# A change to a kernel

A Trainium2 kernel in raw Bass. Each change is traced through the code before it is run; then its result is given, and at the end why.

## The inputs

From the reference program:

~~~python
D_MODEL = 1024
BATCH = 1
SEQ = 256
DEPTH = 1
CONV_DIM = 512
CONV_WIDTH = 31
CONV_GROUPS = 8
N_HEADS = 8
HEAD_DIM = 64
ATTN_DIM = N_HEADS * HEAD_DIM
Q_BLOCK = 128
N_EXPERTS = 64
TOP_K = 8
N_GROUPS = 8
TOPK_GROUPS = 4
EXPERT_DIM = 256
SHARED_DIM = 256
ROUTED_SCALE = 2.5
TOKEN_CHUNK_MAX = 1024
EPS = 1e-6
OFF_CONV = 0
OFF_Q = OFF_CONV + 2 * CONV_DIM
OFF_K = OFF_Q + ATTN_DIM
OFF_V = OFF_K + ATTN_DIM
OFF_F = OFF_V + ATTN_DIM
OFF_GC = OFF_F + N_HEADS
OFF_GA = OFF_GC + D_MODEL
IN_COLS = OFF_GA + D_MODEL
kernel_name = "hybrid_conformer_fox_moe_block"
_drawn_inputs = setup_inputs
def setup_inputs(seed: int = 0) -> dict:
    key = jax.random.key(seed)
    ks = jax.random.split(key, 24)
    L, D = DEPTH, D_MODEL
    f32 = jnp.float32
    def nrm(k, shape, scale):
        return jax.random.normal(k, shape, f32) * scale
    return {
        "x": nrm(ks[0], (BATCH, SEQ, D), 1.0),
        "c": nrm(ks[1], (BATCH, D), 1.0),
        "w_ada": nrm(ks[2], (L, D, 6 * D), 0.1 * D ** -0.5),
        "b_ada": nrm(ks[3], (L, 6 * D), 0.02),
        "norm1_g": 1.0 + nrm(ks[4], (L, D), 0.02),
        "w_in": nrm(ks[5], (L, D, IN_COLS), D ** -0.5),
        "w_dw": nrm(ks[6], (L, CONV_WIDTH, CONV_DIM), CONV_WIDTH ** -0.5),
        "b_dw": nrm(ks[7], (L, CONV_DIM), 0.02),
        "conv_gn_g": 1.0 + nrm(ks[8], (L, CONV_DIM), 0.02),
        "conv_gn_b": nrm(ks[9], (L, CONV_DIM), 0.02),
        "w_conv_out": nrm(ks[10], (L, CONV_DIM, D), CONV_DIM ** -0.5),
        "q_norm_g": 1.0 + nrm(ks[11], (L, HEAD_DIM), 0.02),
        "k_norm_g": 1.0 + nrm(ks[12], (L, HEAD_DIM), 0.02),
        "b_forget": 2.0 + nrm(ks[13], (L, N_HEADS), 0.1),
        "w_attn_out": nrm(ks[14], (L, ATTN_DIM, D), ATTN_DIM ** -0.5),
        "w_out": nrm(ks[15], (L, D, D), D ** -0.5),
        "norm2_g": 1.0 + nrm(ks[16], (L, D), 0.02),
        "w_router": nrm(ks[17], (L, D, N_EXPERTS), D ** -0.5),
        "router_bias": nrm(ks[18], (L, N_EXPERTS), 0.01),
        "w_experts_gate_up": nrm(ks[19], (L, N_EXPERTS, D, 2 * EXPERT_DIM), D ** -0.5),
        "w_experts_down": nrm(ks[20], (L, N_EXPERTS, EXPERT_DIM, D), EXPERT_DIM ** -0.5),
        "w_shared_gate_up": nrm(ks[21], (L, D, 2 * SHARED_DIM), D ** -0.5),
        "w_shared_down": nrm(ks[22], (L, SHARED_DIM, D), SHARED_DIM ** -0.5),
    }
def setup_inputs(seed=0):
    import zlib
    import numpy as np
    out = dict(_drawn_inputs(seed))
    spreads = {}
    factors = {'b_ada': 3.036,
     'norm1_g': 8.0,
     'w_dw': 2.863,
     'b_dw': 8.0,
     'conv_gn_g': 8.0,
     'conv_gn_b': 8.0,
     'q_norm_g': 8.0,
     'k_norm_g': 8.0,
     'b_forget': 8.0,
     'w_attn_out': 3.801,
     'norm2_g': 8.0,
     'router_bias': 6.606}
    for name, (base, spread) in spreads.items():
        noise = np.random.default_rng([zlib.crc32(name.encode()), seed]).standard_normal(out[name].shape)
        drawn = base * np.exp(spread * noise) if base else spread * noise
        out[name] = __import__('jax').numpy.asarray(drawn.astype(out[name].dtype))
    for name, factor in factors.items():
        out[name] = (out[name] * factor).astype(out[name].dtype)
    return out
~~~

## The kernel

This version passes the check below. Parts that the changes do not touch are left out, as marked.

~~~python
import concourse.bass as bass
from concourse import mybir
from contextlib import ExitStack
def hybrid_conformer_fox_moe_block(
    nc, x, c, w_ada, b_ada, norm1_g, w_in, w_dw, b_dw, conv_gn_g, conv_gn_b, w_conv_out, q_norm_g,
    k_norm_g, b_forget, w_attn_out, w_out, norm2_g, w_router, router_bias, w_experts_gate_up,
    w_experts_down, w_shared_gate_up, w_shared_down, out,
):
    fp32, fp32r, i32 = mybir.dt.float32, mybir.dt.float32r, mybir.dt.int32
    ALU = mybir.AluOpType
    ACT = mybir.ActivationFunctionType
    AX = mybir.AxisListType.X
    PART = 128
    SEQ, D = x.shape[1], x.shape[2]
    TH = SEQ // PART
    KD = D // PART
    TAPS, CONV = w_dw.shape[1], w_dw.shape[2]
    KC = CONV // PART
    HEADS, HD = b_forget.shape[1], q_norm_g.shape[1]
# ... lines 20 to 23 left out
    OFF_F = OFF_Q + 3 * ATT
    OFF_G = OFF_F + HEADS
# ... lines 26 to 28 left out
    W = 512
# ... lines 30 to 33 left out
    SLOTW = GU + DN
    QW = GU // 4
    NBUF = 5
    BUFW = KD * W
# ... lines 38 to 40 left out
    with ctx:
        def sb(name, shape, dt=fp32):
            return ctx.enter_context(nc.sbuf_tensor(name, shape, dt))
        def sem(name):
            return ctx.enter_context(nc.semaphore(name))
        with nc.sbuf_tensor("ring", [PART, 4 * SLOTW], fp32) as ring:
# ... lines 47 to 49 left out
        with ExitStack() as early:
# ... lines 51 to 58 left out
            convc = sbe("convc", [PART, KC, TAPS + 3])
            qkg = sbe("qkg", [PART, 2])
            bf = sbe("bf", [HEADS, 1])
            sc = sbe("sc", [PART, KD])
# ... lines 63 to 69 left out
        work = sb("work", [PART, KD * PADDED])
        xs = sb("xs", [PART, TH, D])
# ... lines 72 to 76 left out
        ident = sb("ident", [PART, PART])
# ... lines 78 to 80 left out
        st2 = sb("st2", [PART, 16])
        wcol = sb("wcol", [PART, 1])
        def view(t, at, n, k=None):
            v = t[:, at:at + n]
            return v if k is None else v.rearrange("p (k n) -> p k n", k=k)
        TAIL = NBUF * BUFW
        h1T = view(work, 0, 2048, KD)
        gates = view(work, 2048, 4096, 2 * KD)
        upad = view(work, 6144, KC * 288, KC)
        gsig = view(work, 7296, 1024, KC)
        cacc = view(work, 8320, 1024, KC)
        sqb = view(work, 9344, 1024, KC)
        qk = view(work, 10368, 2048, 2 * KC)
        qksq = view(work, 12416, 2048, 2 * KC)
        v_sb = view(work, 14464, 1024, TH)
        oT = view(work, 15488, 1024, KC)
        router = view(work, 16512, KD * E, KD)
        small = view(work, 17024, 384)
        convrow = work[0:TAPS + 3, 0:CONV]
        qkrow = work[0:2, 512:640]
        crow = work[0:KD, 640:768]
        shift1, G1 = view(ring, TAIL, D), view(ring, TAIL + D, D)
        h1 = view(ring, TAIL + 2 * D, 2 * D, TH)
        gate1, shift2 = view(ring, TAIL, D), view(ring, TAIL + D, D)
# ... lines 105 to 110 stand in the diff
        zf = work[0:HEADS, 9344:9600]
        za = work[0:HEADS, 9600:9856]
        zl = work[0:HEADS, 9856:10112]
        cum = small[0:HEADS, 0:256]
        rs16 = sg[0:16, :]
        prob = view(work, 12416, 768, 2)
        probT = view(work, 13184, 768, 2)
        h2T = view(work, 10368, 2048, KD)
        shT = view(work, 2048, 512, 2)
        shg = view(work, 2560, 512, 2)
        r = {n: work[:, 3072 + 128 * i:3200 + 128 * i].rearrange("p (t e) -> p t e", t=TH)
             for i, n in enumerate(("z", "s", "b", "e", "pre", "m", "rep", "sel"))}
        rbias = work[:, 4096:4096 + E]
        top2 = work[:, 4160:4288].rearrange("p (t g e) -> p t g e", t=TH, g=GROUPS)
        gs = work[:, 4288:4304].rearrange("p (t g) -> p t g", t=TH)
        grank = work[:, 4304:4320].rearrange("p (t g) -> p t g", t=TH)
# ... lines 127 to 132 left out
        first = work[:, 4736:4800]
# ... lines 134 to 140 left out
        Emat = ring[0:E, TAIL:TAIL + SLOTS]
# ... lines 142 to 145 left out
        bank = [ctx.enter_context(nc.psum_tensor(f"bank{i}", [PART, W], fp32)) for i in range(8)]
        acc = bank[4:8]
        psU, psY, psM = bank[0], bank[1:3], bank[3]
        def cols(w, n):
# ... lines 150 to 166 stand in the diff
            return view(ring, (n % NBUF) * BUFW, k * m, k)
        def part(q):
            return (q * QW, QW) if q < 4 else (GU, DN)
        def w_raw(b, q):
            return view(raw, b * SLOTW + part(q)[0], part(q)[1])
        def w_hi(q):
            return view(split, part(q)[0] if q < 4 else 2 * GU, part(q)[1])
        def w_lo(q):
            return view(split, GU + part(q)[0] if q < 4 else 2 * GU + DN, part(q)[1])
        piece_in = [sem(f"piece_in{i}") for i in range(NBUF)]
        gu_in = [sem(f"gu_in{i}") for i in range(2)]
# ... lines 178 to 188 stand in the diff
        unit_done, unit_out_dve, unit_out_act, f_done = map(sem, (
            "unit_done", "unit_out_dve", "unit_out_act", "f_done"))
        qkstat, qkrstd, qkb_done, qk_ready = map(sem, (
            "qkstat", "qkrstd", "qkb_done", "qk_ready"))
        gsig_ready, u_ready, conv_step, f_step = map(sem, ("gsig_ready", "u_ready", "conv_step", "f_step"))
        zf_ready, lf_ready, aug_ready = map(sem, ("zf_ready", "lf_ready", "aug_ready"))
        s_done, max_done, exp_done, p_ready, pT_done, pT_out, o_done, o_out = map(sem, (
            "s_done", "max_done", "exp_done", "p_ready", "pT_done", "pT_out", "o_done", "o_out"))
        mean_done, dmu_ready, csq_ready, var_done, crstd, cb_done, yn_ready, cT_ready = map(sem, (
            "mean_done", "dmu_ready", "csq_ready", "var_done", "crstd", "cb_done", "yn_ready", "cT_ready"))
        yc_done, yc_out, ya_done, ya_out, merged, mo_done, x1_ready = map(sem, (
            "yc_done", "yc_out", "ya_done", "ya_out", "merged", "mo_done", "x1_ready"))
        h2_ready, h2T_ps, h2T_ready, logit_done, sgu_done, shg_ready, shT_ready = map(sem, (
            "h2_ready", "h2T_ps", "h2T_ready", "logit_done", "sgu_done", "shg_ready", "shT_ready"))
        z_ready, ez_ready, sel_out, rank_done, ecol_out, ecum_done, tabs_ps_in, tabs_ps, slotT_ps, slotT_out = map(sem, (
            "z_ready", "ez_ready", "sel_out", "rank_done", "ecol_out", "ecum_done", "tabs_ps_in", "tabs_ps",
            "slotT_ps", "slotT_out"))
        E_ready, m1_done, SS_ready, gather_ps, gather_out_act, gather_out_dve, tabs_ready = map(sem, (
            "E_ready", "m1_done", "SS_ready", "gather_ps", "gather_out_act", "gather_out_dve", "tabs_ready"))
        gu_hi, gu_lo, dn_hi, dn_lo, gu_used, h2r_hi, h2r_lo = map(sem, (
            "gu_hi", "gu_lo", "dn_hi", "dn_lo", "gu_used", "h2r_hi", "h2r_lo"))
        hT_hi, hT_lo, silu_done, act_ready, t_done, aT_hi, aT_lo, si_ready, sit_done, st_ready = map(sem, (
            "hT_hi", "hT_lo", "silu_done", "act_ready", "t_done", "aT_hi", "aT_lo", "si_ready", "sit_done", "st_ready"))
        down_done, y_hi, y_lo, shared_done, all_done, fin = map(sem, (
            "down_done", "y_hi", "y_lo", "shared_done", "all_done", "fin"))
        ADA_B = [1, 2, 3, 4]
# ... lines 215 to 225 stand in the diff
                    sp.wait_ge(*users[n - NBUF])
                    sp.wait_ge(piece_in[n % NBUF], 16 * (n // NBUF))
                sp.dma_start(piece(n), pieces[n]).then_inc(piece_in[n % NBUF], 16)
                if n == 0:
                    sp.dma_start(xs[:, :, :], x[0].rearrange("(t p) d -> p t d", p=PART)).then_inc(x_in, 16)
            def load_item(i, b, wait=False):
                e = sp.value_load(tab[0:1, bass.ds(i + (1 + ITEMS), 1)], min_val=0, max_val=E - 1)
                if wait:
                    sp.wait_ge(gu_lo, i * 4 - 4)
                sp.dma_start(view(raw, b * SLOTW, GU, KD), w_experts_gate_up[0, bass.ds(e, 1), :, :].rearrange(
                    "o (k p) n -> p (o k) n", p=PART)).then_inc(gu_in[b], 16)
                if wait:
                    sp.wait_ge(dn_lo, i - 1)
                sp.dma_start(view(raw, b * SLOTW + GU, DN, KF), w_experts_down[0, bass.ds(e, 1), :, :].rearrange(
                    "o (k p) n -> p (o k) n", p=PART)).then_inc(dn_in[b], 16)
            sp.wait_ge(*users[AOUT])
            sp.wait_ge(*users[SHGU])
            sp.wait_ge(*users[SHD])
            sp.wait_ge(tabs_ready, 1)
# ... lines 245 to 250 left out
            for t in range(TH):
                for n in range(2):
                    sp.wait_ge(fin, t * 2 + n + 1)
                    sp.dma_start(out[0, t * PART:(t + 1) * PART, n * W:(n + 1) * W],
                                 xs[:, t, n * W:(n + 1) * W]).then_inc(out_done, 16)
            sp.wait_ge(out_done, 16 * TH * 2)
        @block.gpsimd
        def _(pool):
            chain = [0]
            def link(ins):
                chain[0] += 1
                ins.then_inc(pool_chain, 1)
                pool.wait_ge(pool_chain, chain[0])
# ... lines 264 to 280 left out
            pool.memset(upad[:, :, 0:TAPS - 1], 0.0).then_inc(upad_zero, 1)
# ... lines 282 to 293 left out
            link(pool.memset(misc[:, :], 0.0))
            for t, rows in ((AU, 32), (BU, 0)):
                for par in range(2):
                    a = t[64 * par + rows:64 * par + rows + HEADS, :, :]
# ... lines 298 to 303 stand in the diff
            pool.wait_ge(iota_ready, 1)
            pool.wait_ge(SS_ready, 8)
            pool.wait_ge(tabs_ready, 1)
            pool.memset(hs[:, :, SLOTS:PADDED], 0.0).then_inc(pad_ready, 1)
            more = pool.value_load(tab[0:1, 0:1], min_val=1, max_val=ITEMS // 2 - 1)
            with pool.Fori(0, more + 1) as g:
# ... lines 310 to 312 left out
        @block.scalar
        def _(a):
            chain = [0]
            def link(ins):
# ... lines 317 to 338 stand in the diff
            a.wait_ge(sqrt_in, 1)
            a.activation(st2[:, 4:6], st2[:, 2:4], ACT.Sqrt).then_inc(sqrt_out, 1)
            for i in range(4):
# ... lines 342 to 348 stand in the diff
                ps = bank[UNIT_B[u % 4]]
                ps2 = ps[:, :].rearrange("p (k n) -> p k n", k=2)
                if kind == "g":
                    a.wait_ge(ada_done, 4)
                    ins = a.activation(gsig[:, 2 * u:2 * u + 2, :], ps2, ACT.Sigmoid)
                elif kind in "qk":
# ... lines 355 to 380 stand in the diff
                    a.wait_ge(pT_done, h - 1)
                ps = bank[S_B[h % 2]]
                a.activation(prob[:, h % 2, 0:PART], ps[:, 0:PART], ACT.Exp, bias=st2[:, 6:7] if h % 2 == 0 else st2[:, 10:11],
                             accum_out=st2[:, 8:9] if h % 2 == 0 else st2[:, 12:13])
                a.activation(prob[:, h % 2, PART:3 * PART], ps[:, PART:3 * PART], ACT.Exp,
# ... lines 386 to 392 stand in the diff
            a.activation(sqb, gsig, ACT.Square).then_inc(csq_ready, 1)
            a.wait_ge(crstd, 1)
            a.activation(rs16[0:8, :], rs16[0:8, :], ACT.Sqrt).then_inc(crstd, 1)
            for k in range(KC):
                a.wait_ge(yn_ready, k // 2 + 1)
                a.activation(cacc[:, k, :], sqb[:, k, :], ACT.Silu, scale=convc[:, k, TAPS + 1:TAPS + 2],
                             bias=convc[:, k, TAPS + 2:TAPS + 3]).then_inc(cT_ready, 1)
            for t in range(TH):
                a.wait_ge(x1_ready, 2 * t + 2)
                a.activation(h2[:, t, :], xs[:, t, :], ACT.Square, accum_out=st2[:, t:t + 1]).then_inc(ss_ready, 1)
            a.dma_start(rbias, router_bias.broadcast_to([PART, E])).then_inc(rb_in, 16)
            a.wait_ge(sqrt_in, 2)
            a.activation(st2[:, 4:6], st2[:, 2:4], ACT.Sqrt).then_inc(sqrt_out, 1)
            for i in range(4):
                a.wait_ge(h2T_ps, i + 1)
                a.activation(h2T[:, 2 * i:2 * i + 2, :], bank[i][:, :].rearrange("p (k n) -> p k n", k=2),
                             ACT.Copy).then_inc(h2T_ready, 1)
            a.wait_ge(z_ready, 1)
            a.activation(r["e"], r["z"], ACT.Exp, scale=-1.0).then_inc(ez_ready, 1)
            a.wait_ge(sgu_done, 1)
            a.activation(shg[:, :, :], bank[1][:, :].rearrange("p (k n) -> p k n", k=2), ACT.Silu).then_inc(shg_ready, 1)
            a.wait_ge(h2_ready, TH)
            a.wait_ge(mo_done, 4)
            a.activation(h2r[:, 0], h2, ACT.Copy).then_inc(h2r_hi, 1)
            def hi(i, b, q):
                if q < 4:
                    a.activation(w_hi(q), w_raw(b, q), ACT.Copy).then_inc(gu_hi, 1)
                else:
                    a.activation(w_hi(q), w_raw(b, q), ACT.Copy).then_inc(dn_hi, 1)
            for i in range(0, 4 * KD, 2):
# ... lines 423 to 425 left out
                a.activation(hs[:, i % KD, (i // KD) * W:(i // KD) * W + W], bank[0][:, :], ACT.Copy).then_inc(gather_out_act, 1)
# ... lines 427 to 434 left out
            def next_input(i):
                p = a.value_load(tab[0:1, bass.ds(i + 1, 1)], min_val=0, max_val=SLOTS)
                a.activation(hT2[:, 0], hs[:, :, bass.ds(p, PART)], ACT.Copy).then_inc(hT_hi, 1)
# ... lines 438 to 441 left out
            def item(i, g, b, last):
# ... lines 443 to 449 left out
                a.activation(sg[:, :], psU[:, 0:F], ACT.Silu).then_inc(silu_done, 1)
# ... lines 451 to 453 left out
                a.activation(aT2[:, 0], psM[:, 0:F].rearrange("p (k n) -> p k n", k=KF), ACT.Copy).then_inc(aT_hi, 1)
# ... lines 455 to 459 left out
                for n in range(2):
                    a.activation(y2[:, 0, n * W:(n + 1) * W], psY[n][:, :], ACT.Copy, scale=wcol[:, 0:1]).then_inc(y_hi, 1)
# ... lines 462 to 464 left out
            with a.Fori(0, more) as g:
# ... lines 466 to 469 left out
        @block.vector
        def _(v):
            chain = [0]
            def link(ins):
# ... lines 474 to 483 stand in the diff
                v.wait_ge(sqrt_out, n)
                link(v.reciprocal(st2[:, 6:8], st2[:, 4:6]))
                link(v.tensor_tensor(st2[:, 8:10], st2[:, 6:8], st2[:, 6:8], ALU.mult))
                link(v.tensor_tensor(st2[:, 8:10], st2[:, 8:10], st2[:, 2:4], ALU.mult))
                link(v.tensor_scalar(st2[:, 8:10], st2[:, 8:10], -0.5, 1.5, ALU.mult, ALU.add))
                link(v.tensor_tensor(st2[:, 14:16], st2[:, 6:8], st2[:, 8:10], ALU.mult))
            v.wait_ge(ss_ready, TH)
            rstd()
            def ada_sum(j, n, ks):
                w = piece(n)
                for k in ks:
                    if k == 0:
                        v.wait_ge(piece_in[n % NBUF], 16 * (n // NBUF + 1))
                        if j >= 2:
                            v.wait_ge(ada_done, j - 1)
                        ins = v.tensor_scalar(adac[:, j % 2, :], w[:, 0, :], sc[:, 0:1], None, ALU.mult)
                    else:
                        ins = v.scalar_tensor_tensor(adac[:, j % 2, :], w[:, k, :], sc[:, k:k + 1], adac[:, j % 2, :],
                                                     ALU.mult, ALU.add)
                    if k < KD - 1:
# ... lines 504 to 511 stand in the diff
                if j < 2:
                    v.tensor_copy(dst, bank[ADA_B[j]][:, :]).then_inc(ada1_out, 1)
                else:
                    v.wait_ge(n1_in, 16)
                    v.scalar_tensor_tensor(dst, bank[ADA_B[j]][:, :], 1.0, dst, ALU.add, ALU.mult).then_inc(ada1_out, 1)
            rstd2(1)
            v.wait_ge(ada1_out, 4)
            for t in range(TH):
                link(v.scalar_tensor_tensor(h1[:, t, :], xs[:, t, :], st2[:, 14 + t:15 + t], G1, ALU.mult, ALU.mult))
                v.tensor_tensor(h1[:, t, :], h1[:, t, :], shift1, ALU.add).then_inc(h1_ready, 1)
            v.wait_ge(upad_zero, 1)
            for u in (2, 3):
                v.wait_ge(unit_done, u + 1)
                v.wait_ge(unit_out_act, u - 1)
                k = 2 * (u - 2)
                v.tensor_tensor(upad[:, k:k + 2, TAPS - 1:TAPS - 1 + SEQ],
                                bank[UNIT_B[u % 4]][:, :].rearrange("p (k n) -> p k n", k=2),
                                gsig[:, k:k + 2, :], ALU.mult).then_inc(unit_out_dve, 1)
            v.wait_ge(rows_out, 1)
            v.wait_ge(unit_out_dve, 2)
# ... lines 532 to 544 stand in the diff
                v.wait_ge(qkb_done, i + 1)
                v.scalar_tensor_tensor(qk[:, 2 * i:2 * i + 2, :], qk[:, 2 * i:2 * i + 2, :],
                                       qkg[:, i // 2:i // 2 + 1],
                                       bank[UNIT_B[i % 4]][:, :].rearrange("p (k n) -> p k n", k=2),
                                       ALU.mult, ALU.mult).then_inc(qk_ready, 1)
            v.wait_ge(lf_ready, 1)
            link(v.tensor_scalar(za, zf, 0.0, None, ALU.min))
            link(v.tensor_tensor(zl, za, zl, ALU.subtract))
# ... lines 553 to 560 left out
            def head_max(h):
# ... lines 562 to 564 left out
                v.tensor_reduce(st2[:, o:o + 1], ps[:, 0:PART], AX, ALU.max, negate=True).then_inc(max_done, 1)
                v.tensor_reduce(st2[:, o + 1:o + 2], ps[:, PART:3 * PART], AX, ALU.max, negate=True).then_inc(max_done, 1)
            def head_norm(h):
# ... lines 568 to 570 left out
                v.tensor_scalar(prob[:, h % 2, 0:PART], prob[:, h % 2, 0:PART], st2[:, o:o + 1], None, ALU.mult)
                v.tensor_scalar(prob[:, h % 2, PART:3 * PART], prob[:, h % 2, PART:3 * PART], st2[:, o + 1:o + 2],
                                None, ALU.mult).then_inc(p_ready, 1)
            def head_pT(h):
                v.wait_ge(pT_done, h + 1)
                if h >= 2:
                    v.wait_ge(o_done, h - 1)
                v.tensor_copy(probT[:, h % 2, :], bank[PT_B[h % 2]][:, 0:3 * PART]).then_inc(pT_out, 1)
# ... lines 579 to 597 stand in the diff
                v.tensor_tensor(gsig[:, 2 * i:2 * i + 2, :], cacc[:, 2 * i:2 * i + 2, :],
                                bank[6 + i][:, :].rearrange("p (k n) -> p k n", k=2), ALU.subtract).then_inc(dmu_ready, 1)
            v.wait_ge(var_done, 1)
            v.tensor_scalar(rs16[0:8, :], bank[0][0:8, 0:SEQ], EPS, None, ALU.add).then_inc(crstd, 1)
            v.wait_ge(crstd, 2)
            v.reciprocal(rs16[0:8, :], rs16[0:8, :]).then_inc(crstd, 1)
            for i in range(2):
                v.wait_ge(cb_done, i + 1)
                v.tensor_tensor(sqb[:, 2 * i:2 * i + 2, :], gsig[:, 2 * i:2 * i + 2, :],
# ... lines 607 to 616 stand in the diff
                v.tensor_tensor(g, g, gates[:, KD + 2 * i:KD + 2 * i + 2, :], ALU.add).then_inc(merged, 1)
            v.wait_ge(ada2_out, 8)
            for t in range(TH):
                for n in range(2):
                    i = 2 * t + n
                    v.wait_ge(mo_done, i + 1)
                    link(v.tensor_tensor(cacc[:, 0:2, :].rearrange("p k n -> p (k n)"), bank[i][:, :],
                                         gate1[:, n * W:(n + 1) * W], ALU.mult))
                    v.tensor_tensor(xs[:, t, n * W:(n + 1) * W], xs[:, t, n * W:(n + 1) * W],
                                    cacc[:, 0:2, :].rearrange("p k n -> p (k n)"), ALU.add).then_inc(x1_ready, 1)
# ... lines 627 to 629 left out
            v.wait_ge(ss_ready, 2 * TH)
            rstd()
            rstd2(2)
            for t in range(TH):
                link(v.scalar_tensor_tensor(h2[:, t, :], xs[:, t, :], st2[:, 14 + t:15 + t], G2, ALU.mult, ALU.mult))
                v.tensor_tensor(h2[:, t, :], h2[:, t, :], shift2, ALU.add).then_inc(h2_ready, 1)
# ... lines 636 to 687 left out
            v.tensor_scalar(slotm[:, :, :], slotm[:, :, :], -1.0, None, ALU.add).then_inc(slotT_out, 1)
# ... lines 689 to 691 left out
            v.tensor_tensor(ecol[:, 1:2], ecol2[:, 0:1], ecol2[:, 1:2], ALU.add).then_inc(ecol_out, 1)
# ... lines 693 to 705 left out
            v.scalar_tensor_tensor(jt[:, 2, :], jt[:, 0, :], ecum[:, 0:1], jt[:, 1, :], ALU.add, ALU.mult).then_inc(tabs_ps_in, 1)
# ... lines 707 to 726 left out
            v.tensor_tensor(h2r[:, 1], h2, h2r[:, 0].bitcast(fp32), ALU.subtract).then_inc(h2r_lo, 1)
# ... lines 728 to 735 left out
            for q in range(4):
                if q < 3:
                    select(q + 1)
                for i in range(KD * q + 1, KD * (q + 1), 2):
                    v.wait_ge(gather_ps, i + 1)
                    v.tensor_copy(hs[:, i % KD, q * W:(q + 1) * W], bank[1][:, :]).then_inc(gather_out_dve, 1)
            v.wait_ge(gather_ps, 4 * KD)
            v.tensor_scalar(ST[:, :], iota[:, 0:SEQ], 0.0, None, ALU.mult).then_inc(st_ready, 1)
# ... lines 744 to 765 left out
            def item(i, b, last):
# ... lines 767 to 778 left out
                v.reduce_sum(wcol[:, 0:1], psU[:, 0:SEQ], AX).then_inc(st_ready, 1)
# ... lines 780 to 784 left out
                for n in range(2):
                    v.wait_ge(y_hi, i * 2 + n + 1)
                    v.scalar_tensor_tensor(y2[:, 1, n * W:(n + 1) * W], psY[n][:, :], wcol[:, 0:1],
                                           y2[:, 0, n * W:(n + 1) * W].bitcast(fp32), ALU.mult, ALU.subtract).then_inc(y_lo, 1)
# ... lines 789 to 794 left out
            for t in range(TH):
                for n in range(2):
                    link(v.tensor_tensor(iota[:, 0:W], acc[2 * t + n][:, :], gate2[:, n * W:(n + 1) * W], ALU.mult))
                    xo = xs[:, t, n * W:(n + 1) * W]
                    v.tensor_tensor(xo, xo, iota[:, 0:W], ALU.add).then_inc(fin, 1)
                    v.wait_ge(fin, 2 * t + n + 1)
        @block.tensor
        def _(pe):
            mm, tr = nc.tensor.matmul, nc.tensor.transpose
            def arrived(n):
# ... lines 805 to 818 stand in the diff
                   stop=True).then_inc(ada_done, 1)
# ... lines 820 to 825 stand in the diff
                        if i == 0 and kk == 0:
                            pe.wait_ge(h1_ready, TH)
                            pe.wait_ge(rows_out, 1)
                        k = 2 * i + kk
                        ins = tr(bank[H1T_B[i]][:, kk * SEQ + t * PART:kk * SEQ + (t + 1) * PART],
                                 h1[:, t, k * PART:(k + 1) * PART], ident[:, :])
# ... lines 832 to 873 stand in the diff
                ins.then_inc(qkb_done, 1)
            def scores(h):
                b, base, j = bank[S_B[h % 2]], 64 * (h % 2), h // 2
                if h >= 2:
                    pe.wait_ge(exp_done, h - 1)
                for q, o, keys in ((0, 0, PART), (1, PART, SEQ)):
                    qs = slice(q * PART, (q + 1) * PART)
                    mm(b[:, o:o + keys], qk[base:base + HD, j, qs], qk[base:base + HD, KC + j, 0:keys], start=True, stop=False)
# ... lines 882 to 884 left out
            def transposes(h):
# ... lines 886 to 888 left out
                for i in range(3):
                    o = (0, 1, 2)[i] * PART
                    ins = tr(bank[PT_B[h % 2]][:, o:o + PART], prob[:, h % 2, o:o + PART], ident[:, :])
                ins.then_inc(pT_done, 1)
# ... lines 893 to 901 stand in the diff
                   start=False, stop=True).then_inc(o_done, 1)
            pe.wait_ge(qk_ready, 4)
            pe.wait_ge(aug_ready, 1)
            scores(0)
# ... lines 906 to 918 stand in the diff
                ins.then_inc(mean_done, 1)
            pe.wait_ge(csq_ready, 1)
            pe.wait_ge(exp_done, HEADS)
            for k in range(KC):
                ins = mm(bank[0][0:8, 0:SEQ], headsum[:, k, 0:8], sqb[:, k, :], start=(k == 0), stop=(k == KC - 1))
            ins.then_inc(var_done, 1)
            w = arrived(COUT)
            wa = arrived(AOUT)
            pe.wait_ge(o_out, 4)
# ... lines 928 to 944 left out
            pe.wait_ge(cT_ready, KC)
# ... lines 946 to 992 left out
            mm(bank[3][0:E, 256:258], before[0:E, 0:E], ecol, start=True, stop=True).then_inc(ecum_done, 1)
            pe.wait_ge(tabs_ps_in, 1)
            mm(bank[3][0:1, 0:ITEMS], ones[0:E, 0:1], jt[:, 2, :], start=True, stop=True)
            mm(bank[3][0:1, ITEMS:2 * ITEMS], enum[:, :], jt[:, 1, :], start=True, stop=True).then_inc(tabs_ps, 1)
# ... lines 997 to 1040 left out
            def item(i):
# ... lines 1042 to 1064 left out
                for n in range(2):
                    cols = slice(n * W, (n + 1) * W)
# ... lines 1067 to 1096 left out
~~~

## The check

Each version is built for the chip and then run in the instruction-level simulator with its race detector on. The run must end, and the outputs must be finite and agree with the reference within bounds. A version can fail by a data race, a semaphore race, a deadlock, NaN or inf, wrong values, a read of memory that it has not written, or a refusal by the build. The simulator fills memory that was never written with NaN and refuses most reads of bytes that still belong to an earlier tile. The race detector takes semaphore waits and drains, with what follows from them, as order. Queue order serves between TensorE's matmuls and transposes, except in the row-tile case below; on another engine it does not order a compute instruction's write after an earlier compute instruction's read, whatever the distance. It also counts as data races, when nothing orders them, two engines on one PSUM bank and 32-partition quadrant, reads included; two matmuls from different row tiles of one tiling mode into one bank and quadrant; and two Pool instructions in which different Q7 cores both read or both write the same 16 partitions, the cores being counted from each operand's start partition. A wait on an engine's compute instruction covers its earlier compute instructions. Most reads of SBUF or PSUM bytes last written under another tensor's name are refused, padding included.

## Change 1, to the kernel above

~~~diff
--- before.py
+++ after.py
@@ -105,6 +105,7 @@
         h2 = view(ring, TAIL + 2 * D, 2 * D, TH)
         G2, n2g = view(work, 0, D), view(work, D, D)
         bada = view(iota, 0, 1536, 3)
+        adat = ring[:, TAIL + 2 * D:TAIL + 2 * D + W]
         adac = view(work, 7296, 2 * W, 2)
         AU = view(misc, 0, 1024, KC)
         BU = view(misc, 1024, 1024, KC)
@@ -150,17 +151,19 @@
             return w[0, :, n:n + W].rearrange("(k p) n -> p k n", p=PART)
         pieces = [cols(w_ada, W * j) for j in range(4)]
         pieces += [cols(w_in, n) for n in (CONV, 0, OFF_Q, OFF_Q + ATT, OFF_Q + 2 * ATT)]
-        pieces += [cols(w_in, OFF_G + W * j) for j in range(4)]
-        pieces += [cols(w_ada, W * j) for j in range(4, 12)]
+        for j in range(4):
+            pieces += [cols(w_in, OFF_G + W * j), cols(w_ada, W * (4 + 2 * j)), cols(w_ada, W * (5 + 2 * j))]
         pieces += [w_conv_out[0].rearrange("(k p) n -> p k n", p=PART),
                    w_attn_out[0].rearrange("(k p) n -> p k n", p=PART)]
         pieces += [cols(w_out, 0), cols(w_out, W), cols(w_shared_gate_up, 0),
                    w_shared_down[0].rearrange("(k p) n -> p k n", p=PART)]
-        (ADA1, INP, ADA2, COUT, AOUT, WOUT, SHGU, SHD) = (0, 4, 13, 21, 22, 23, 25, 26)
+        (ADA1, INP, GATEP, COUT, AOUT, WOUT, SHGU, SHD) = (0, 4, 9, 21, 22, 23, 25, 26)
+        ADA2 = [GATEP + 3 * (j // 2) + 1 + j % 2 for j in range(8)]
         def used_by():
             users = [(adac_ready, j + 1) for j in range(4)]
-            users += [(unit_done, 2 * j + 2) for j in range(9)]
-            users += [(adac_ready, j + 1) for j in range(4, 12)]
+            users += [(unit_done, 2 * j + 2) for j in range(5)]
+            for j in range(4):
+                users += [(unit_done, 2 * (5 + j) + 2), (adac_ready, 5 + j), (adac_pool, j + 1)]
             return users + [(yc_done, 4), (ya_done, 4), (mo_done, 3), (mo_done, 4), (sgu_done, 2), (shared_done, 1)]
         def piece(n):
             k, m = pieces[n].shape[1:]
@@ -178,11 +181,12 @@
         dn_in = [sem(f"dn_in{i}") for i in range(2)]
         x_in, row_in, n1_in, n2_in, bada_in, wf_in, bf_in, rw_in, rb_in, out_done = map(sem, (
             "x_in", "row_in", "n1_in", "n2_in", "bada_in", "wf_in", "bf_in", "rw_in", "rb_in", "out_done"))
-        upad_zero = sem("upad_zero")
+        upad_zero, gates_ready = sem("upad_zero"), sem("gates_ready")
         cst, pool_chain, sel_ready, aug_zero, iota_ready, pad_ready = map(sem, (
             "cst", "pool_chain", "sel_ready", "aug_zero", "iota_ready", "pad_ready"))
         dve_chain, act_chain = sem("dve_chain"), sem("act_chain")
-        rowsT, rows_out, sc_ready, adac_ready = map(sem, ("rowsT", "rows_out", "sc_ready", "adac_ready"))
+        rowsT, rows_out, sc_ready, adac_ready, adac_pool, cT_in, c_in = map(sem, (
+            "rowsT", "rows_out", "sc_ready", "adac_ready", "adac_pool", "cT_in", "c_in"))
         ada_done, ada1_out, ada2_out = map(sem, ("ada_done", "ada1_out", "ada2_out"))
         ss_ready, sqrt_in, sqrt_out, h1_ready, h1T_ps, h1T_ready = map(sem, (
             "ss_ready", "sqrt_in", "sqrt_out", "h1_ready", "h1T_ps", "h1T_ready"))
@@ -215,11 +219,11 @@
         H1T_B = [5, 6, 7, 0]
         UNIT_B = [1, 2, 3, 4]
         UNITS = ["g", "g", "a", "a", "q", "q", "k", "k", "v", "v"] + ["m"] * 8
-        S_B, PT_B, O_B = [0, 1], [2, 3], [4, 5]
+        S_B, PT_B, O_B, ADA2_B, M_B = [0, 1], [2, 3], 4, 5, [6, 7]
         block = ctx.enter_context(nc.Block())
         @block.sync
         def _(sp):
-            sp.dma_start(crow, c[0].rearrange("(k p) -> k p", p=PART)).then_inc(row_in, 16)
+            sp.dma_start(crow, c[0].rearrange("(k p) -> k p", p=PART)).then_inc(c_in, 16)
             users = used_by()
             for n in range(len(pieces)):
                 if n >= NBUF:
@@ -298,6 +302,21 @@
                     pool.affine_select(out=a, in_=a, compare_op=ALU.not_equal, fill=1.0, base=-par,
                                        pattern=[[-2, KC], [0, SEQ]], channel_multiplier=1).then_inc(aug_zero, 1)
                     pool.wait_ge(aug_zero, (1 if t is BU else 0) * 2 + par + 1)
+            pool.wait_ge(sc_ready, 1)
+            pool.wait_ge(h1T_ps, 4)
+            for j in range(1, 8, 2):
+                n = ADA2[j]
+                w = piece(n)
+                pool.wait_ge(piece_in[n % NBUF], 16 * (n // NBUF + 1))
+                pool.wait_ge(ada_done, 4 + j - 1)
+                link(pool.tensor_scalar(adac[:, 1, :], w[:, 0, :], sc[:, 0:1], None, ALU.mult))
+                for k in range(1, KD):
+                    link(pool.tensor_scalar(adat, w[:, k, :], sc[:, k:k + 1], None, ALU.mult))
+                    ins = pool.tensor_tensor(adac[:, 1, :], adac[:, 1, :], adat, ALU.add)
+                    if k < KD - 1:
+                        link(ins)
+                ins.then_inc(adac_pool, 1)
+                pool.wait_ge(adac_pool, j // 2 + 1)
             pool.wait_ge(ada_done, 12)
             pool.iota(iota[:, :], pattern=[[1, PADDED]], base=0, channel_multiplier=0,
                       allow_small_or_imprecise_dtypes=True).then_inc(iota_ready, 1)
@@ -317,22 +336,22 @@
                 chain[0] += 1
                 ins.then_inc(act_chain, 1)
                 a.wait_ge(act_chain, chain[0])
+            for q in range(4):
+                a.dma_start(bada[32 * q:32 * q + 1, :, :],
+                            b_ada[0:1, q * 1536:(q + 1) * 1536].rearrange("o (k n) -> o k n", k=3)).then_inc(bada_in, 16)
+            a.dma_start(G1, norm1_g.broadcast_to([PART, D])).then_inc(n1_in, 16)
             for i, (src, n) in enumerate(((w_dw[0], TAPS), (b_dw, 1), (conv_gn_g, 1), (conv_gn_b, 1))):
                 a.dma_start(convrow[(0, TAPS, TAPS + 1, TAPS + 2)[i]:(0, TAPS, TAPS + 1, TAPS + 2)[i] + n, :],
                             src).then_inc(row_in, 16)
             for i, g in enumerate((q_norm_g, k_norm_g)):
                 for half in range(2):
                     a.dma_start(qkrow[i:i + 1, half * HD:(half + 1) * HD], g).then_inc(row_in, 16)
-            for q in range(4):
-                a.dma_start(bada[32 * q:32 * q + 1, :, :],
-                            b_ada[0:1, q * 1536:(q + 1) * 1536].rearrange("o (k n) -> o k n", k=3)).then_inc(bada_in, 16)
-            a.dma_start(G1, norm1_g.broadcast_to([PART, D])).then_inc(n1_in, 16)
             a.dma_start(bf[:, :], b_forget[0].rearrange("(h o) -> h o", o=1)).then_inc(bf_in, 16)
             with nc.allow_non_contiguous_dma(reason="eight columns of w_in"):
                 a.dma_start(wf[:, :, :], w_in[0, :, OFF_F:OFF_F + HEADS].rearrange("(k p) n -> p k n", p=PART)).then_inc(wf_in, 16)
             a.dma_start(router, w_router[0].rearrange("(k p) n -> p k n", p=PART)).then_inc(rw_in, 16)
-            a.wait_ge(rowsT, 1)
-            a.activation(sc[:, :], bank[0][:, 0:KD], ACT.Silu).then_inc(sc_ready, 1)
+            a.wait_ge(cT_in, 1)
+            a.activation(sc[:, :], bank[5][:, 0:KD], ACT.Silu).then_inc(sc_ready, 1)
             a.wait_ge(x_in, 16)
             for t in range(TH):
                 a.activation(h1[:, t, :], xs[:, t, :], ACT.Square, accum_out=st2[:, t:t + 1]).then_inc(ss_ready, 1)
@@ -342,7 +361,7 @@
                 a.wait_ge(h1T_ps, i + 1)
                 a.activation(h1T[:, 2 * i:2 * i + 2, :], bank[H1T_B[i]][:, :].rearrange("p (k n) -> p k n", k=2),
                              ACT.Copy).then_inc(h1T_ready, 1)
-            for u, kind in enumerate(UNITS):
+            for u, kind in enumerate(UNITS[:10]):
                 if kind == "a":
                     continue
                 a.wait_ge(unit_done, u + 1)
@@ -355,26 +374,28 @@
                     c0 = 2 * (u - 4)
                     a.activation(qk[:, c0:c0 + 2, :], ps2, ACT.Copy)
                     ins = a.activation(qksq[:, c0:c0 + 2, :], ps2, ACT.Square)
-                elif kind == "v":
+                else:
                     ins = a.activation(v_sb[:, u - 8, :], ps[:, :], ACT.Copy)
-                else:
-                    ins = a.activation(gates[:, 2 * (u - 10):2 * (u - 10) + 2, :], ps2, ACT.Sigmoid)
                 ins.then_inc(unit_out_act, 1)
-                if u == 9:
+                if u == 7:
                     a.wait_ge(f_done, 1)
                     a.wait_ge(bf_in, 16)
                     a.activation(zf, bank[5][0:HEADS, 0:SEQ], ACT.Identity, bias=bf[:, 0:1]).then_inc(zf_ready, 1)
-            a.wait_ge(qkstat, 2)
-            a.activation(rs16[:, :], rs16[:, :], ACT.Sqrt).then_inc(qkrstd, 1)
-            a.wait_ge(zf_ready, 1)
-            link(a.activation(za, zf, ACT.Abs))
-            link(a.activation(za, za, ACT.Exp, scale=-1.0))
-            a.activation(zl, za, ACT.Ln, bias=1.0).then_inc(lf_ready, 1)
+                    a.wait_ge(zf_ready, 1)
+                    link(a.activation(za, zf, ACT.Abs))
+                    link(a.activation(za, za, ACT.Exp, scale=-1.0))
+                    a.activation(zl, za, ACT.Ln, bias=1.0).then_inc(lf_ready, 1)
+                    a.wait_ge(qkstat, 2)
+                    a.activation(rs16[:, :], rs16[:, :], ACT.Sqrt).then_inc(qkrstd, 1)
             def ada_out(j):
                 dst = (gate1, shift2, G2, gate2[:, :])[j // 2][:, (j % 2) * W:(j % 2) * W + W]
                 a.wait_ge(ada_done, 4 + j + 1)
-                a.activation(dst, bank[6 + j % 2][:, :], ACT.Identity if j // 2 == 2 else ACT.Copy,
+                a.activation(dst, bank[ADA2_B][:, :], ACT.Identity if j // 2 == 2 else ACT.Copy,
                              bias=1.0 if j // 2 == 2 else 0.0).then_inc(ada2_out, 1)
+            def gate_out(h):
+                a.wait_ge(unit_done, 10 + h + 1)
+                a.activation(gates[:, 2 * h:2 * h + 2, :], bank[M_B[h % 2]][:, :].rearrange("p (k n) -> p k n", k=2),
+                             ACT.Copy).then_inc(unit_out_act, 1)
             for h in range(HEADS):
                 a.wait_ge(max_done, 2 * h + 2)
                 if h >= 2:
@@ -386,7 +407,12 @@
                              bias=st2[:, 7:8] if h % 2 == 0 else st2[:, 11:12],
                              accum_out=st2[:, 9:10] if h % 2 == 0 else st2[:, 13:14]).then_inc(exp_done, 1)
                 if h >= 1:
+                    gate_out(h - 1)
                     ada_out(h - 1)
+            gate_out(HEADS - 1)
+            a.wait_ge(unit_out_act, 16)
+            for i in (1, 0):
+                a.activation(gates[:, i * KD:(i + 1) * KD, :], gates[:, i * KD:(i + 1) * KD, :], ACT.Sigmoid).then_inc(gates_ready, 1)
             ada_out(HEADS - 1)
             a.dma_start(n2g, norm2_g.broadcast_to([PART, D])).then_inc(n2_in, 16)
             a.wait_ge(dmu_ready, 2)
@@ -474,10 +500,6 @@
                 chain[0] += 1
                 ins.then_inc(dve_chain, 1)
                 v.wait_ge(dve_chain, chain[0])
-            v.wait_ge(sc_ready, 1)
-            v.tensor_copy(convc[:, :, :], bank[0][:, 64:64 + KC * (TAPS + 3)].rearrange("p (k n) -> p k n", k=KC))
-            v.tensor_copy(qkg[:, 1:2], bank[0][:, 241:242])
-            v.tensor_scalar(qkg[:, 0:1], bank[0][:, 240:241], HD ** -0.5, None, ALU.mult).then_inc(rows_out, 1)
             def rstd():
                 v.tensor_scalar(st2[:, 2:4], st2[:, 0:2], 1.0 / D, EPS, ALU.mult, ALU.add).then_inc(sqrt_in, 1)
             def rstd2(n):
@@ -504,8 +526,13 @@
                         link(ins)
                     else:
                         ins.then_inc(adac_ready, 1)
+            v.wait_ge(sc_ready, 1)
             for j in range(4):
                 ada_sum(j, ADA1 + j, range(KD))
+            v.wait_ge(rowsT, 1)
+            v.tensor_copy(convc[:, :, :], bank[0][:, 64:64 + KC * (TAPS + 3)].rearrange("p (k n) -> p k n", k=KC))
+            v.tensor_copy(qkg[:, 1:2], bank[0][:, 241:242])
+            v.tensor_scalar(qkg[:, 0:1], bank[0][:, 240:241], HD ** -0.5, None, ALU.mult).then_inc(rows_out, 1)
             for j in range(4):
                 v.wait_ge(ada_done, j + 1)
                 dst = (shift1, G1)[j // 2][:, (j % 2) * W:(j % 2) * W + W]
@@ -532,13 +559,21 @@
             for k in range(KC):
                 v.tensor_scalar(cacc[:, k, :], upad[:, k, 0:SEQ], convc[:, k, 0:1], convc[:, k, TAPS:TAPS + 1],
                                 ALU.mult, ALU.add).then_inc(conv_step, 1)
-            with v.Fori(1, TAPS) as j:
-                for k in range(KC):
-                    v.wait_ge(conv_step, (j - 1) * KC + k + 1)
-                    v.scalar_tensor_tensor(cacc[:, k, :], upad[:, k, bass.ds(j, SEQ)], convc[:, k, bass.ds(j, 1)],
-                                           cacc[:, k, :], ALU.mult, ALU.add).then_inc(conv_step, 1)
+            taps_done = [1]
+            def taps(n):
+                first, last = taps_done[0], min(taps_done[0] + n, TAPS)
+                taps_done[0] = last
+                if first == last:
+                    return
+                with v.Fori(first, last) as j:
+                    for k in range(KC):
+                        v.wait_ge(conv_step, (j - 1) * KC + k + 1)
+                        v.scalar_tensor_tensor(cacc[:, k, :], upad[:, k, bass.ds(j, SEQ)], convc[:, k, bass.ds(j, 1)],
+                                               cacc[:, k, :], ALU.mult, ALU.add).then_inc(conv_step, 1)
+            taps(14)
             v.wait_ge(qkstat, 1)
             v.tensor_scalar(rs16[:, :], bank[6][0:16, 0:SEQ], EPS, None, ALU.add).then_inc(qkstat, 1)
+            taps(2)
             v.wait_ge(qkrstd, 1)
             v.reciprocal(rs16[:, :], rs16[:, :]).then_inc(qkrstd, 1)
             for i in range(4):
@@ -579,19 +614,23 @@
             def head_out(h):
                 if h % 2 == 1:
                     v.wait_ge(o_done, h + 1)
-                    v.tensor_copy(oT[:, h // 2, :], bank[O_B[(h // 2) % 2]][:, 0:SEQ]).then_inc(o_out, 1)
+                    v.tensor_copy(oT[:, h // 2, :], bank[O_B][:, 0:SEQ]).then_inc(o_out, 1)
             for step in range(HEADS + 1):
                 if step < HEADS:
                     head_max(step)
-                    ada_sum(4 + step, ADA2 + step, range(KD // 2))
+                taps(1)
                 if step >= 1:
                     head_norm(step - 1)
+                if step < HEADS and step % 2 == 0:
+                    ada_sum(4 + step, ADA2[step], range(KD // 2))
+                if step >= 1:
                     head_pT(step - 1)
-                if step < HEADS:
-                    ada_sum(4 + step, ADA2 + step, range(KD // 2, KD))
-                if step >= 1:
-                    if step >= 2:
-                        head_out(step - 2)
+                if step < HEADS and step % 2 == 0:
+                    ada_sum(4 + step, ADA2[step], range(KD // 2, KD))
+                else:
+                    taps(2)
+                if step >= 2:
+                    head_out(step - 2)
             head_out(HEADS - 1)
             for i in range(2):
                 v.wait_ge(mean_done, i + 1)
@@ -607,10 +646,14 @@
                                 bank[1 + i][:, :].rearrange("p (k n) -> p k n", k=2), ALU.mult).then_inc(yn_ready, 1)
             for i in range(4):
                 v.wait_ge(ya_done, i + 1)
+                if i == 0:
+                    v.wait_ge(gates_ready, 1)
                 v.tensor_tensor(gates[:, KD + 2 * i:KD + 2 * i + 2, :], gates[:, KD + 2 * i:KD + 2 * i + 2, :],
                                 bank[3 + i][:, :].rearrange("p (k n) -> p k n", k=2), ALU.mult).then_inc(ya_out, 1)
             for i in range(4):
                 v.wait_ge(yc_done, i + 1)
+                if i == 0:
+                    v.wait_ge(gates_ready, 2)
                 g = gates[:, 2 * i:2 * i + 2, :]
                 v.tensor_tensor(g, g, bank[3 + i][:, :].rearrange("p (k n) -> p k n", k=2), ALU.mult).then_inc(yc_out, 1)
                 v.wait_ge(yc_out, i + 1)
@@ -805,14 +848,13 @@
                 pe.wait_ge(piece_in[n % NBUF], 16 * (n // NBUF + 1))
                 return piece(n)
             pe.wait_ge(cst, 2)
-            pe.wait_ge(row_in, 16 * 9)
-            tr(bank[0][:, 0:KD], crow, ident[0:KD, 0:KD])
-            n = TAPS + 3
-            for k in range(KC):
-                tr(bank[0][:, 64 + n * k:64 + n * (k + 1)], convrow[:, k * PART:(k + 1) * PART], ident[0:n, 0:n])
-            tr(bank[0][:, 240:242], qkrow, ident[0:2, 0:2]).then_inc(rowsT, 1)
+            pe.wait_ge(c_in, 16)
+            tr(bank[5][:, 0:KD], crow, ident[0:KD, 0:KD]).then_inc(cT_in, 1)
             def ada(j, b):
-                pe.wait_ge(adac_ready, j + 1)
+                if j < 4 or j % 2 == 0:
+                    pe.wait_ge(adac_ready, j + 1 if j < 4 else j // 2 + 3)
+                else:
+                    pe.wait_ge(adac_pool, (j - 3) // 2)
                 mm(b[:, :], ones[:, :], adac[:, j % 2, :], start=True, stop=False)
                 q = j // 3
                 mm(b[:, :], ones[32 * q:32 * q + 1, :], bada[32 * q:32 * q + 1, j % 3, :], start=False,
@@ -820,6 +862,12 @@
             pe.wait_ge(bada_in, 64)
             for j in range(4):
                 ada(j, bank[ADA_B[j]])
+            pe.wait_ge(row_in, 16 * 8)
+            n = TAPS + 3
+            for k in range(KC):
+                tr(bank[0][:, 64 + n * k:64 + n * (k + 1)], convrow[:, k * PART:(k + 1) * PART], ident[0:n, 0:n])
+            tr(bank[0][:, 240:242], qkrow, ident[0:2, 0:2]).then_inc(rowsT, 1)
+            pe.wait_ge(sc_ready, 1)
             for i in range(4):
                 for kk in range(2):
                     for t in range(TH):
@@ -832,42 +880,45 @@
                 ins.then_inc(h1T_ps, 1)
             pe.wait_ge(h1T_ready, 4)
             pe.wait_ge(ada1_out, 4)
-            for u, kind in enumerate(UNITS):
-                b = bank[UNIT_B[u % 4]]
+            def project_in(u, halves):
+                w = piece(INP + u // 2 if u < 10 else GATEP + 3 * ((u - 10) // 2))
+                b = bank[UNIT_B[u % 4] if u < 10 else M_B[u % 2]]
+                for kk in halves:
+                    m = 2 * (u % 2) + kk
+                    for k in range(KD):
+                        ins = mm(b[:, kk * SEQ:(kk + 1) * SEQ], w[:, k, m * PART:(m + 1) * PART],
+                                 h1T[:, k, :], start=(k == 0), stop=(k == KD - 1))
+                if kk == 1:
+                    ins.then_inc(unit_done, 1)
+            for u, kind in enumerate(UNITS[:10]):
                 if u >= 4:
                     p = u - 4
                     if p in (2, 3):
                         pe.wait_ge(unit_out_dve, p - 1)
                     else:
                         pe.wait_ge(unit_out_act, p + 1 if p < 2 else p - 1)
-                if u % 2 == 0:
-                    w = arrived(INP + u // 2)
+                w = arrived(INP + u // 2)
                 if kind == "v":
                     for k in range(KD):
-                        ins = mm(b[:, :], h1T[:, k, (u % 2) * PART:(u % 2 + 1) * PART], w[:, k, :],
+                        ins = mm(bank[UNIT_B[u % 4]][:, :], h1T[:, k, (u % 2) * PART:(u % 2 + 1) * PART], w[:, k, :],
                                  start=(k == 0), stop=(k == KD - 1))
+                    ins.then_inc(unit_done, 1)
                 else:
-                    for kk in range(2):
-                        m = 2 * (u % 2) + kk
-                        for k in range(KD):
-                            ins = mm(b[:, kk * SEQ:(kk + 1) * SEQ], w[:, k, m * PART:(m + 1) * PART],
-                                     h1T[:, k, :], start=(k == 0), stop=(k == KD - 1))
-                ins.then_inc(unit_done, 1)
-                if u == 9:
+                    project_in(u, (0, 1))
+                if u == 7:
                     pe.wait_ge(wf_in, 16)
                     for k in range(KD):
                         ins = mm(bank[5][0:HEADS, 0:SEQ], wf[:, k, :], h1T[:, k, :], start=(k == 0), stop=(k == KD - 1))
                     ins.then_inc(f_done, 1)
-                if u == 10:
+                if u == 8:
                     pe.wait_ge(unit_out_act, 6)
                     pe.wait_ge(sel_ready, 1)
                     for k in range(2 * KC):
                         ins = mm(bank[6][0:16, 0:SEQ], headsum[:, k, :], qksq[:, k, :], start=(k == 0), stop=(k == 2 * KC - 1))
                     ins.then_inc(qkstat, 1)
             pe.wait_ge(qkrstd, 2)
+            pe.wait_ge(unit_out_act, 8)
             for i in range(4):
-                if i == 0:
-                    pe.wait_ge(unit_out_act, 16)
                 for kk in range(2):
                     ins = mm(bank[UNIT_B[i % 4]][:, kk * SEQ:(kk + 1) * SEQ], headrow[:, 2 * i + kk, :], rs16[:, :],
                              start=True, stop=True)
@@ -893,9 +944,9 @@
             def values(h):
                 base, j = 64 * (h % 2), h // 2
                 pe.wait_ge(pT_out, h + 1)
-                if h % 2 == 0 and h >= 4:
-                    pe.wait_ge(o_out, j - 1)
-                b = bank[O_B[j % 2]]
+                if h % 2 == 0 and h >= 2:
+                    pe.wait_ge(o_out, j)
+                b = bank[O_B]
                 mm(b[base:base + HD, 0:PART], v_sb[:, 0, h * HD:(h + 1) * HD], probT[:, h % 2, 0:PART], start=True, stop=True)
                 mm(b[base:base + HD, PART:SEQ], v_sb[:, 0, h * HD:(h + 1) * HD], probT[:, h % 2, PART:SEQ], start=True, stop=False)
                 mm(b[base:base + HD, PART:SEQ], v_sb[:, 1, h * HD:(h + 1) * HD], probT[:, h % 2, SEQ:3 * PART],
@@ -906,13 +957,19 @@
             for h in range(HEADS):
                 if h + 1 < HEADS:
                     scores(h + 1)
+                arrived(GATEP + 3 * (h // 2))
+                if h >= 2:
+                    pe.wait_ge(unit_out_act, 8 + h - 1)
+                project_in(10 + h, (0,))
                 transposes(h)
+                project_in(10 + h, (1,))
                 values(h)
-                if h >= 2:
-                    pe.wait_ge(ada2_out, h - 1)
-                ada(4 + h, bank[6 + h % 2])
+                if h >= 1:
+                    pe.wait_ge(ada2_out, h)
+                ada(4 + h, bank[ADA2_B])
             pe.wait_ge(conv_step, TAPS * KC)
             pe.wait_ge(ada2_out, 8)
+            pe.wait_ge(unit_out_act, 16)
             for i in range(2):
                 for kk in range(2):
                     ins = mm(bank[6 + i][:, kk * SEQ:(kk + 1) * SEQ], blk[:, :], cacc[:, 2 * i + kk, :], start=True, stop=True)
~~~

### Trace

1. Hunks in order.
 - `adat`: 512 columns of `ring` from TAIL+2D.
 - `pieces`/`used_by`: 9, 12, 15, 18 are gate pieces; 10, 11, 13, 14, 16, 17, 19, 20 are w_ada.
 - New semaphores: `gates_ready`, `adac_pool`, `cT_in`, `c_in`.
 - `O_B` becomes bank 4, `ADA2_B` bank 5, `M_B` banks 6 and 7.
 - `crow` moves to `c_in`.
 - Pool sums odd j into `adac[:, 1, :]`.
 - ACT: DMA order changes, `sc` comes from bank 5, units stop at 10, the `u == 7` block moves up, and `gate_out` copies are followed by late sigmoids.
 - DVE: row constants move after the first sums, `taps` splits the convolution, even j are summed inside the head steps.
 - PE: `c` transpose in bank 5, row transposes later, the eight gate projections inside the head loop.

2. `crow` and the row constants. `c_in` gets one DMA (16). `row_in` keeps 4+4 DMAs, so 16*8 matches. PE transposes into bank 5, and ACT reads it under `cT_in`. The next bank-5 writer is H1T_B[0]=5, behind `pe.wait_ge(sc_ready, 1)`. Bank 0 is read by DVE and reused as H1T_B[3] after `pe.wait_ge(rows_out, 1)`. `convrow` and `qkrow` lie in the h1T region; ACT writes h1T only after `h1T_ps`, hence after `rows_out`.

3. Early-unit counts. ACT units give g 2, q 2, k 2, v 2 = 8 on `unit_out_act`. At u=7 the count reaches 6 before the block that waits for `qkstat` 2. PE at u=8 needs 6 and increments `qkstat`; DVE supplies the second increment after `taps(14)`. No cycle forms here. The wait for 8 before the `headrow` matmuls covers both v copies.

4. Tap count. `taps_done` starts at 1; 14 and 2 make 17. Even steps 0 to 6 add 1 each, odd steps 3 each: 4+12 = 16, capped at 31. All 31 taps are done, so PE's `conv_step` wait can be met.

5. Does each `ada` wait name the right sum? Even j=4, 6, 8, 10 wait for `adac_ready` 5, 6, 7, 8. Odd j=5, 7, 9, 11 wait for `adac_pool` 1 to 4. DVE increments four times plus four, Pool four times. `used_by` has `5 + j` and `j + 1`, which agree.

6. Pool's new operands. `adat` overlays h1, whose last readers are the PE transposes; `pool.wait_ge(h1T_ps, 4)` closes that. All operands are in SBUF. `adac[:, 1, :]` is work 7296+512 to 8320, and `gsig` is work 7296 to 8320, so this write covers gsig k=2 and 3. Who still reads those?
 - DVE reads `gsig[:, k:k + 2, :]` for u=3 with k=2, incrementing `unit_out_dve` to 2.
 - Pool at j=1 waits for `sc_ready`, `h1T_ps`, `ada_done` ≥ 4 and piece 11 on `piece_in[1]` ≥ 48.

7. What does piece 11 imply? SP waits `users[11 - 5]` = users[6] = `(unit_done, 6)`, which means units 0 to 5. PE's waits there are u=4: `unit_out_act` 1, and u=5: `unit_out_act` 2. The `unit_out_dve` waits belong to u=6 and u=7. So `unit_done` 6 covers ACT's write of gsig but not DVE's read for u=3. No other printed Pool wait reaches that read; parts of the Pool code before it are left out. On the printed lines, Pool's j=1 write and DVE's u=3 read are unordered: a write-after-read race. The slow DMA makes it unlikely to corrupt data, but the detector counts order and not distance.

8. Banks in the head loop. Bank 5 holds the forget logits until ACT's `zf`, which precedes `lf_ready`; PE waits `aug_ready` before `scores(0)`. Bank 6 holds qkstat, read by DVE before `qkrstd` 2. `values` waits `o_out` ≥ j for bank 4, and `ada` waits `ada2_out` ≥ h for bank 5. `project_in(10 + h)` waits `unit_out_act` 8+h-1, the copy of unit 10+h-2, the previous holder of that M bank. These close.

9. Are the operands of the moved projections still alive? `project_in` reads `h1T[:, k, :]` for k=0 to 7, that is work 0 to 2048. In the old order every gate projection preceded the second ada group. Now units 10 to 17 run at h=0 to 7, beside `ada_out(0)` to `ada_out(7)`. The destinations are `(gate1, shift2, G2, gate2[:, :])[j // 2]`. For j=4 and 5 that is `G2 = view(work, 0, D)`: work 0 to 512, then 512 to 1024, which is h1T k=0 to 3.

10. When does `ada_out(4)` write? ACT at loop h=5 does `gate_out(4)`, then `ada_out(4)`, which waits `ada_done` ≥ 9, incremented by `ada(8)` at PE h=4. PE at h=5 then runs `project_in(15, ...)`, whose waits are `unit_out_act` ≥ 12 and the piece's arrival. Unit 15 belongs to piece 9+3*2 = 15, already arrived for unit 14. Nothing makes ACT wait for `unit_done` 16 before writing work 0 to 512. The ACT write and the PE read of h1T k=0, 1 are unordered: a second data race.

11. The next trip is certain corruption. `ada(9)` at PE h=5 waits `ada2_out` ≥ 5, so `ada_out(4)` has finished. `project_in(16)` at h=6 therefore reads 1+scale2 values where h1T k=0, 1 stood. `ada(10)` at h=6 waits `ada2_out` ≥ 6, so unit 17 reads four overwritten k blocks. Gate columns for heads 6 and 7 of the projection would be finite and wrong, on every schedule.

12. Remaining places. ACT waits `unit_out_act` 16 before the sigmoids, and DVE waits `gates_ready` 1 for the upper half and 2 for the lower, matching order `(1, 0)`. `n2g` at work 1024 is loaded after `ada_out(7)`, hence after all projections. The mean matmuls wait for `unit_out_act` 16 before banks 6 and 7.

13. Ranking. The gsig race of step 7 comes first in time, then the h1T/G2 race of step 10; the wrong values of step 11 appear only at the final comparison. With the race detector on, an unordered access is expected to be reported before outputs are compared. The forecast is a data race, with wrong values as the fallback.

Verdict before the run: it fails with a data race (chance of passing: 2 in 100).

### Result

The version failed with a data race.

~~~text
RaceCondition: Single-core race (core 0)
WRITE(work) without proper synchronization with prior op READ(work) which is DVE instruction #51, but this WRITE is only synchronized with DVE instructions through #49.
Prior Instruction I-1015 : DVE TensorTensor wait:S[unit_out_act]>=2 out=[dt.float32@work_set+6750:[[17408, 128], [288, 2], [1, 256]]] in=[dt.float32@bank4_set:[[512, 128], [1, 512]], dt.float32@work_set+7808:[[17408, 128], [1, 512]]] op=AluOpType.mult  update:S[unit_out_dve]++1
Current Instruction I-339 :  PL TensorScalarPtr wait:S[ada_done]>=4 out=[dt.float32@work_set+7808:[[17408, 128], [1, 512]]] in=[dt.float32@ring_set+4096:[[24576, 128], [1, 512]], dt.float32@sc_set:[[8, 128], [1, 1]]] op0=AluOpType.mult reverse0=False op1=AluOpType.bypass reverse1=False apply_transpose=False is_tensor_scalar_addr=False is_scalar_tensor_tensor=False is_tensor_tensor_scan=False negate_second_output=False  update:S[pool_chain]++1
~~~

## Trying a fix

Step 7 found this: DVE's I-1015, waiting for `unit_out_act` 2, reads work+7808; Pool's I-339 overwrites it, ordered only through DVE #49 instead of #51. Pool needs `unit_out_dve` 2. The h1T overwrite of steps 10 and 11 is mended too, by taking G2 last.

~~~diff
--- before.py
+++ after.py
@@ -152,6 +152,6 @@
         pieces = [cols(w_ada, W * j) for j in range(4)]
         pieces += [cols(w_in, n) for n in (CONV, 0, OFF_Q, OFF_Q + ATT, OFF_Q + 2 * ATT)]
-        for j in range(4):
-            pieces += [cols(w_in, OFF_G + W * j), cols(w_ada, W * (4 + 2 * j)), cols(w_ada, W * (5 + 2 * j))]
+        for j, s in enumerate((0, 1, 3, 2)):
+            pieces += [cols(w_in, OFF_G + W * j), cols(w_ada, W * (4 + 2 * s)), cols(w_ada, W * (5 + 2 * s))]
         pieces += [w_conv_out[0].rearrange("(k p) n -> p k n", p=PART),
                    w_attn_out[0].rearrange("(k p) n -> p k n", p=PART)]
@@ -305,4 +305,5 @@
             pool.wait_ge(sc_ready, 1)
             pool.wait_ge(h1T_ps, 4)
+            pool.wait_ge(unit_out_dve, 2)
             for j in range(1, 8, 2):
                 n = ADA2[j]
@@ -389,8 +390,10 @@
                     a.activation(rs16[:, :], rs16[:, :], ACT.Sqrt).then_inc(qkrstd, 1)
             def ada_out(j):
-                dst = (gate1, shift2, G2, gate2[:, :])[j // 2][:, (j % 2) * W:(j % 2) * W + W]
+                dst = (gate1, shift2, gate2[:, :], G2)[j // 2][:, (j % 2) * W:(j % 2) * W + W]
                 a.wait_ge(ada_done, 4 + j + 1)
-                a.activation(dst, bank[ADA2_B][:, :], ACT.Identity if j // 2 == 2 else ACT.Copy,
-                             bias=1.0 if j // 2 == 2 else 0.0).then_inc(ada2_out, 1)
+                if j // 2 == 3:
+                    a.wait_ge(unit_done, 18)
+                a.activation(dst, bank[ADA2_B][:, :], ACT.Identity if j // 2 == 3 else ACT.Copy,
+                             bias=1.0 if j // 2 == 3 else 0.0).then_inc(ada2_out, 1)
             def gate_out(h):
                 a.wait_ge(unit_done, 10 + h + 1)
@@ -857,6 +860,6 @@
                     pe.wait_ge(adac_pool, (j - 3) // 2)
                 mm(b[:, :], ones[:, :], adac[:, j % 2, :], start=True, stop=False)
-                q = j // 3
-                mm(b[:, :], ones[32 * q:32 * q + 1, :], bada[32 * q:32 * q + 1, j % 3, :], start=False,
+                q, brow = divmod(j if j < 8 else j ^ 2, 3)
+                mm(b[:, :], ones[32 * q:32 * q + 1, :], bada[32 * q:32 * q + 1, brow, :], start=False,
                    stop=True).then_inc(ada_done, 1)
             pe.wait_ge(bada_in, 64)
~~~

The Pool wait orders both gsig reads. G2 is now written only after `unit_done` 18, so h1T is dead; weights, bias rows and destinations swap together. ACT stalls in `ada_out(6)`, but unit 17 needs only `unit_out_act` 14 and the transposes of head 7, both fed by earlier ACT work, so no cycle forms. The remaining risk is a fault in the left-out lines, such as an early use of gate2's memory. Chance of passing: 80 in 100.

The patched version passed the check.

The pass confirms the Pool wait together with the new order of the second sums. The patched version was not run on a chip. The patch cures both faults: `G2` receives its chunks only after `unit_done` 18, and weights, bias rows and destinations are swapped alike. No run tested the swap alone. It gives up the overlap of `ada_out(6)` with unit 17; at `ada_out(7)` the same wait adds no order.

## Why change 1 failed

The rule comes from the check: a write must be ordered, by semaphore waits or drains and what follows from them, after an earlier read of the same bytes on another engine. Before the change DVE made these sums itself, after `v.wait_ge(unit_out_dve, 2)`. The same rule covers ACT's write of `G2` over `h1T`; before the change PE issued every gate projection ahead of the second sums' matmuls.

On a chip the engines are also unordered, and the Trainium skill's page "Trainium Architecture — The Big Picture" calls unsynchronised access a real hazard. The load of piece 11 probably lets the `gsig` read finish first, so harm from that pair is unclear (not run).

The trace in hindsight. Steps 6 and 7 decided it. Step 7 allowed for left-out Pool lines; the result settles that none of them orders the pair. Its remark that corruption is unlikely was a guess on timing.

The second fault, of steps 9 to 11, recounts correctly, but the failing run stopped before it, so no message shows it. The patched version lacks it: the `gate2` chunks come before the `G2` chunks, and ACT writes `G2` only once unit 17, the last reader of `h1T`, is done. A wait for `unit_done` 18 in front of the old `ada_out(4)` would have deadlocked, because `ada(9)` waits for `ada2_out` 5 and stands in PE's queue ahead of units 16 and 17.

To carry over. When a sum moves to another engine, list each earlier reader of its destination under every aliased view, and find the semaphore the new engine itself waits on, tracing DMA arrival back to its exact count. When projections move later, check which views overwrite their inputs meanwhile.
